# A change to a kernel

A Trainium2 kernel in raw Bass. Each change is traced through the code before it is run; then its result is given, and at the end why.

## The inputs

From the reference program:

~~~python
D_MODEL = 2048
BATCH = 1
SEQ = 256
DEPTH = 2
CHUNK = 64
N_MIXERS = 2
Q_BLOCK = 128
MLA_HEADS = 16
QK_NOPE = 128
QK_ROPE = 64
V_HEAD = 128
Q_LORA = 512
KV_LORA = 512
ROPE_THETA = 10000.0
MLA_QK = QK_NOPE + QK_ROPE
MLA_WIDTH = MLA_HEADS * V_HEAD
MLA_IN = Q_LORA + KV_LORA + QK_ROPE + MLA_WIDTH
ML_HEADS = 8
ML_QK = 128
ML_V = 256
ML_QK_WIDTH = ML_HEADS * ML_QK
ML_WIDTH = ML_HEADS * ML_V
CONV_W = 4
ML_IN = 2 * ML_QK_WIDTH + 2 * ML_WIDTH + 2 * ML_HEADS + ML_WIDTH
ALPHA = (2 * DEPTH) ** 0.25
BETA = (8 * DEPTH) ** -0.25
EPS = 1e-6
DEPTH_2 = 1
HEAD_DIM = 128
N_HEADS_A = D_MODEL // 256
N_KV_A = max(1, N_HEADS_A // 4)
N_HEADS_B = D_MODEL // 256
GRID_W = 64
NA_ROWS = 8
NA_COLS = 16
ROPE_AXIS_DIM = HEAD_DIM // 2
D_FF = -(-(8 * D_MODEL) // (3 * 256)) * 256
NORM_EPS = 1e-6
D_IN = sum(IN_SPLITS)
_drawn_inputs = setup_inputs
def setup_inputs(seed=0):
    out = dict(first_inputs(seed))
    for name, value in second_inputs(seed + 1).items():
        if name != "x":
            out[name + "_2"] = value
    return out
def setup_inputs(seed=0):
    import zlib
    import numpy as np
    out = dict(_drawn_inputs(seed))
    spreads = {}
    factors = {'mla_q_norm': 8.0,
     'mla_kv_norm': 8.0,
     'ml_conv_b': 8.0,
     'ml_head_norm': 8.0,
     'b_ada_2': 3.21,
     'norm1_w_2': 8.0,
     'q_norm_w_2': 8.0,
     'k_norm_w_2': 8.0,
     'nat_rpb_2': 8.0,
     'norm2_w_2': 3.644}
    for name, (base, spread) in spreads.items():
        noise = np.random.default_rng([zlib.crc32(name.encode()), seed]).standard_normal(out[name].shape)
        drawn = base * np.exp(spread * noise) if base else spread * noise
        out[name] = __import__('jax').numpy.asarray(drawn.astype(out[name].dtype))
    for name, factor in factors.items():
        out[name] = (out[name] * factor).astype(out[name].dtype)
    return out
~~~

## The kernel

This version passes the check below. Parts that the changes do not touch are left out, as marked.

~~~python
from contextlib import ExitStack
import concourse.bass as bass
from concourse import mybir
import numpy as np
ALU = mybir.AluOpType
ACT = mybir.ActivationFunctionType
AX_X = mybir.AxisListType.X
F32 = mybir.dt.float32
F32R = mybir.dt.float32r
I32 = mybir.dt.int32
P = 128
SEQ = 256
TOK = SEQ // P
D = 2048
KD = D // P
COLS = 1024
HALF = 512
RING = 4
# ... lines 19 to 29 left out
D_FF = 5632
KF = D_FF // P
FFN_PASSES = D_FF // HALF
# ... lines 33 to 57 left out
B_MERGE = B_VB + 16
B_WO = B_MERGE + 96
B_FFN = B_WO + 32
B_DOWN = B_FFN + 16 * FFN_PASSES
# ... lines 62 to 70 left out
GROUP = {}
LAST_IN_GROUP = {}
FREED = {}
SPLIT_BASE = {}
# ... lines 75 to 80 left out
    GROUP[_name], LAST_IN_GROUP[_name] = _group, _last[_group]
    _last[_group] = _name
    _kind = _who.rstrip("0123456789")
    SPLIT_BASE[_name] = _total[_kind]
# ... lines 85 to 95 left out
for _p in range(FFN_PASSES):
    LAST_BLOCK[f"ffn{_p}"] = B_FFN + 16 * (_p + 1)
BANKS_BEFORE = {_name: 4 * _n for _n, _name in enumerate(
    ("cT", "x1Ta", "x1Tb", "yTa", "yTb", "hTa", "hTb", "mTa", "mTb", "h2Ta", "h2Tb"))}
TURN_COUNT = {}
for _name in GROUP:
# ... lines 102 to 110 left out
N_UNITS = sum(ADA_BESIDE.values()) // KD
def two_block_kernel(nc, positions, x, xT, pack, const, gate_b, qk_norm, rpbT, mla_w_in, mla_w_qb, mla_w_kvb,
# ... lines 113 to 116 left out
    with ExitStack() as ctx:
# ... lines 118 to 124 left out
        XH = at("XH", 48, [P, KD, SEQ], F32R)
        XL = at("XL", 64, [P, KD, SEQ], F32R)
# ... lines 127 to 132 left out
        small_raw = at("small_raw", 128, [P, KD, ROPE])
        small_hi = at("small_hi", 132, [P, KD, ROPE], F32R)
        small_lo = at("small_lo", 136, [P, KD, ROPE], F32R)
# ... lines 136 to 139 left out
        xT_raw = at("xT_raw", 168, [P, KD, SEQ])
# ... lines 141 to 181 left out
        FH = at("FH", 112, [P, KF, SEQ], F32R)
        FL = at("FL", 156, [P, KF, SEQ], F32R)
# ... lines 184 to 186 left out
        tmp = at("tmp", 200, [P, COLS])
        ident = at("ident", 204, [P, P])
# ... lines 189 to 235 left out
        ps = ctx.enter_context(nc.psum_tensor("ps", [P, 8 * HALF], F32))
        w_landed = [sem(f"w_landed{i}") for i in range(RING)]
        hi_ready, lo_ready = sem("hi_ready"), sem("lo_ready")
        block_done = sem("block_done")
        tiles_turned = sem("tiles_turned")
        turn_done = sem("turn_done")
        tile_split = sem("tile_split")
        taps_done = sem("taps_done")
        product_done = sem("product_done")
        freed_sem = {"act": sem("act_freed"), "dve": sem("dve_freed"), "split": tile_split, "taps": taps_done,
                     "product": product_done}
# ... lines 247 to 252 left out
        def ev(name):
            if name not in events:
                events[name] = sem("e_" + name)
            return events[name]
# ... lines 257 to 260 left out
        def bank(S, n):
            return ((n + 4) % 8 if S is A1 else n) * HALF
# ... lines 263 to 267 left out
        def complete(name):
            if name in BANKS_BEFORE:
                return tiles_turned, BANKS_BEFORE[name] + 4
            return (block_done, LAST_BLOCK[name]) if name in LAST_BLOCK else (turn_done, TURN_COUNT[name])
        def grp(name):
            return GROUP[name] * 4 * HALF
        def T(name, tok, w=COLS):
            g = grp(name) + tok * 2 * HALF
            return ps[:, g:g + w]
        def landed(n, j):
            two = max(0, min(n + 1, B_DOWN) - B_FFN)
            two = (two + RING - 1 - j) // RING if two > 0 else 0
            return 16 * (n // RING + 1 + two)
        def acc_part(u):
            vec, part = u // 4, (u % 4) * HALF
            if vec in (2, 5):
# ... lines 284 to 289 stand in the diff
            def rows(w, k):
                return w[bass.ds(k * P, P), :] if not isinstance(k, int) else w[k * P:(k + 1) * P, :]
            def stream(n0, nb, source):
                first = 0
                if n0 == 0:
                    for j in range(RING):
                        dst, src = source(j, j)
                        sp.dma_start(dst, src).then_inc(w_landed[j], 16)
                    for q in range(1, 4):
                        load_x(q)
                    first = 1
                with sp.Fori(first, nb // RING) as g:
                    for j in range(RING):
                        dst, src = source(RING * g + j, j)
                        sp.wait_ge(lo_ready, n0 + RING * g + j - RING + 1)
                        sp.dma_start(dst, src).then_inc(w_landed[j], 16)
# ... lines 306 to 338 left out
            def two_rows(k, j):
                src = pairs[k] if isinstance(k, int) \
                    else pairs[bass.ds(k, 1), :, :, :].rearrange("b p a n -> (b p) a n")
# ... lines 342 to 352 left out
            with sp.Fori(0, FFN_PASSES) as q:
                with sp.Fori(0, KD // RING) as g:
                    for j in range(RING):
                        for part, mat in enumerate((w_gate[0], w_up[0])):
                            sp.wait_ge(lo_ready, 16 * q + (RING * g + (B_FFN + j - RING + 1)))
                            sp.dma_start(raw[:, j, part * HALF:(part + 1) * HALF],
                                         mat[bass.ds((RING * g + j) * P, P), bass.ds(q * HALF, HALF)]) \
                              .then_inc(w_landed[j], 16)
            for q in range(2):
                stream(B_DOWN + KF * q, KF, plain(w_down[0], q * COLS))
# ... lines 363 to 369 left out
        def _(pool):
            def load(name, dst, src):
                pool.dma_start(dst, src).then_inc(ev(name), 16)
# ... lines 373 to 375 left out
            def bcast(dst, row):
                return dst, row.partition_broadcast(P)
            def ada_units(u0, u1):
                def four(u, g, wait):
                    for j in range(RING):
                        if wait:
                            pool.wait_ge(ada_used, 16 * u + (RING * g + (j - RING + 1)))
                        pool.dma_start(ada_raw[:, j, :],
                                       w_ada[0][bass.ds((RING * g + j) * P, P), bass.ds(u * HALF, HALF)]) \
                            .then_inc(ada_landed[j], 16)
                if u0 == 0:
                    four(0, 0, False)
                    with pool.Fori(1, KD // RING) as g:
                        four(0, g, True)
                    u0 = 1
                with pool.Fori(u0, u1) as u:
                    with pool.Fori(0, KD // RING) as g:
                        four(u, g, True)
# ... lines 394 to 398 left out
            load("ident", ident[:, :], cst("ident"))
            load("pos", pos_i[:, :], positions)
            load("inv_freq", inv_freq[:, :], cst("inv_freq"))
            init_acc(0, acc_s[:, :, :].rearrange(flat), 0, 2 * D, 1)
            pool.wait_ge(block_done, 8)
# ... lines 404 to 424 left out
            load("select", select[:, :, :].rearrange(flat), cst("select", 0, 8))
            ada_units(7, 12)
            pool.wait_ge(tile_split, SPLIT_BASE["yTb"] + 8)
            load("rows1", *bcast(row_w[:, :], ln_w[1:2, :]))
            load("rows1", *bcast(row_b[:, :], ln_b[1:2, :]))
            load("tables2", cos2[:, :, :].rearrange(flat), cst("cos"))
            load("tables2", sin2[:, :, :].rearrange(flat), cst("sin"))
# ... lines 432 to 441 left out
            init_acc(2, acc_s[:, :, :].rearrange(flat), 3 * D, 2 * D, 3)
            ada_units(12, 15)
            pool.wait_ge(*complete("g1"))
# ... lines 445 to 449 left out
        def _(act):
# ... lines 451 to 455 left out
            def hi_block(n, j, count):
                act.wait_ge(w_landed[j], count)
                if not isinstance(n, int) or n >= RING:
                    act.wait_ge(block_done, n - RING + 1)
                nc.scalar.copy(hi[:, j, :], raw[:, j, :]).then_inc(hi_ready, 1)
            def first4(n0):
                for j in range(RING):
                    hi_block(n0 + j, j, landed(n0 + j, j))
            def first3(n0):
                for j in range(RING - 1):
                    hi_block(n0 + j, j, landed(n0 + j, j))
            def fourth(n0):
                hi_block(n0 + 3, 3, landed(n0 + 3, 3))
            def rest(n0, nb, g0=1):
                c0 = landed(n0, 0)
                with act.Fori(g0, nb // RING) as g:
                    for j in range(RING):
                        hi_block(RING * g + (n0 + j), j, 16 * g + c0)
            def rest_blocks(n0, b0, b1, before=lambda b: None):
                for b in range(b0, b1):
                    before(b)
                    hi_block(n0 + b, b % RING, landed(n0 + b, b % RING))
            def turn(name):
                act.wait_ge(*complete(name))
                return grp(name)
# ... lines 481 to 497 left out
            def operand_full(names, event, gain, shift):
                for n, name in enumerate(names):
                    g = grp(name)
                    for k in range(8):
# ... lines 502 to 504 left out
                        if kk >= 4 and kk % 2 == 0:
                            act.wait_ge(tile_split, SPLIT_BASE[names[0]] + kk // 2 - 1)
# ... lines 507 to 520 left out
            def attention(S, units, pr, prT, nm, rs, keys, H):
                for i in range(units + 6):
                    if 2 <= i < units + 2:
# ... lines 524 to 529 left out
                        nc.scalar.copy(prT[:, u % 2, 0:nk], ps[:, b:b + nk]).then_inc(S["copied"], 1)
# ... lines 531 to 538 left out
                    if i >= 6 and i % 2 == 0:
                        h = (i - 6) // 2
                        act.wait_ge(S["backed"], h + 1)
                        nc.scalar.copy(H(h), ps[:, bank(S, 7):bank(S, 7) + SEQ]).then_inc(S["hi"], 1)
            for q in range(4):
                act.wait_ge(ev(f"xT{q}"), 16)
                nc.scalar.copy(XH[:, 4 * q:4 * q + 4, :], xT_raw[:, 4 * q:4 * q + 4, :]).then_inc(ev("x_hi"), 1)
# ... lines 546 to 548 left out
            nc.scalar.activation(c_act[:, :], pk[:, PACK["c"][0]:PACK["c"][0] + 16], ACT.Silu).then_inc(ev("c_act"), 1)
# ... lines 550 to 554 left out
            g = turn("c")
            for i in range(4):
                if i >= 2:
                    act.wait_ge(ev("c_squares"), i - 1)
                nc.scalar.activation(tmp[:, (i % 2) * HALF:(i % 2 + 1) * HALF], ps[:, g + i * HALF:g + (i + 1) * HALF],
                                     ACT.Square, accum_out=ss[:, i:i + 1]).then_inc(ev("c_squares"), 1)
            act.wait_ge(ev("small1"), 16)
            nc.scalar.copy(small_hi[:, :, :], small_raw[:, :, :]).then_inc(ev("small_hi"), 1)
            rest(B_Z, 16)
            first4(B_Z + 16)
            each_tok("z0", lambda t: z_tok[:, t, 0:COLS], ACT.Silu)
            act.wait_ge(*complete("kr"))
            nc.scalar.copy(krf[:, :], ps[0:ROPE, grp("kr"):grp("kr") + SEQ]).then_inc(freed_sem["act"], 1)
# ... lines 568 to 570 left out
            each_tok("z1", lambda t: z_tok[:, t, COLS:], ACT.Silu)
            whole("krT", krT[:, :], width=SEQ)
            g = grp("cT")
# ... lines 574 to 580 left out
            whole("qn0", qT[:, 0:8, :].rearrange(flat), MLA_SCALE)
            first4(B_QR)
            whole("qn1", qT[:, 8:16, :].rearrange(flat), MLA_SCALE)
            first4(B_KN)
            each_tok("qr", lambda t: qr_tok[:, t].rearrange(flat), None, MLA_SCALE)
            first4(B_KN + 4)
            first4(B_V)
            whole("kn1", kT[:, 8:16, :].rearrange(flat))
# ... lines 589 to 592 left out
            attention(A1, 32, prob, probT, nmax, rsum, lambda u: P * (1 + u % 2), lambda h: XH[:, h, :])
# ... lines 594 to 603 left out
            def conv_before(q):
                g = grp(("mlq", "mlk")[q])
                def do(b):
# ... lines 607 to 611 left out
                    if 7 <= b < 15:
                        act.wait_ge(taps_done, 8 * q + b - 6)
                        nc.scalar.activation(qkT[:, b - 7, q, :], conv_tmp[:, b - 7, :], ACT.Silu).then_inc(ev("qk"), 1)
                return do
            first4(B_CONV + 16)
            turn("mlq")
            rest_blocks(B_CONV + 16, 4, 16, conv_before(0))
            act.wait_ge(ev("small2"), 32)
            nc.scalar.copy(small_hi[:, :, 0:40], small_raw[:, :, 0:40]).then_inc(ev("small_hi"), 1)
            first4(B_VOZ)
            turn("mlk")
            rest_blocks(B_VOZ, 4, 16, conv_before(1))
# ... lines 624 to 642 left out
            def heads_before(b):
# ... lines 644 to 647 left out
                if b >= 9 and (b - 9) % 4 == 0:
                    h = (b - 9) // 4
                    for tok in range(TOK):
# ... lines 651 to 654 left out
                        nc.scalar.activation(tmp[:, (u % 4) * ML_V:(u % 4 + 1) * ML_V], h_tok[:, h, tok, :], ACT.Square,
                                             accum_out=ss[:, u:u + 1]).then_inc(M2["sq"], 1)
            rest_blocks(B_VOZ + 64, 4, 19, heads_before)
            each_tok("mz0", lambda t: z_tmp[:, t, :], ACT.Silu)
            rest_blocks(B_VOZ + 64, 19, 35, heads_before)
            act.wait_ge(ev("z_used"), 1)
            each_tok("mz1", lambda t: z_tmp[:, t, :], ACT.Silu)
            for name, k0, b0, b1 in (("yTa", 0, 3, 8), ("yTb", 8, 8, 16)):
                for k in range(8):
                    if k % 2 == 0:
                        bank_turned(name, k // 2)
                    o = grp(name) + k * SEQ
                    nc.scalar.mul(XH[:, k0 + k, :], ps[:, o:o + SEQ], col("head_norm", k0 + k)).then_inc(M2["hi"], 1)
                    if k0 == 0 and k == 3:
                        heads_before(37)
                rest_blocks(B_LO, b0, b1)
            first4(B_LO + 16)
            act.wait_ge(ev("toep"), 16)
            nc.scalar.copy(toep_r[:, :], toep[:, :]).then_inc(ev("toep_r"), 1)
            act.wait_ge(ev("rel"), 64)
            nc.scalar.copy(rel_parts[:, :, :], rel[:, :, :]).then_inc(ev("rel_hi"), 1)
            rest(B_LO + 16, 16)
            first4(B_QA)
            for name, kc0, kc1 in (("biasa", 0, 40), ("biasb", 40, GRID_W)):
                g = turn(name)
                for c0 in range(kc0, kc1, 10):
                    n = min(10, kc1 - c0)
                    o = g + (c0 - kc0) // 10 * HALF
                    ins = nc.scalar.copy(na_bias[:, c0:c0 + n].rearrange("p c h i -> p (c h i)"),
# ... lines 684 to 694 left out
            each_tok("qa", lambda t: qa_tok[:, t].rearrange(flat))
            rest(B_KVA, 8)
            first4(B_QB)
            each_tok("kva", lambda t: kva_tok[:, t].rearrange(flat), width=HALF)
            rest(B_QB, 16)
            first4(B_KB)
            whole("qb", qbT[:, :, :].rearrange(flat), HD_SCALE)
            rest(B_KB, 16)
            first4(B_VB)
            whole("kb", kbT[:, :, :].rearrange(flat))
# ... lines 705 to 707 left out
            whole("g1", g_row[:, :])
            whole("qaT", qaT[:, :, :].rearrange(flat), HD_SCALE)
            whole("kaT", kaT[:, :, :].rearrange(flat), width=2 * SEQ)
# ... lines 711 to 723 left out
            for name in ("mTa", "mTb"):
                g = grp(name)
                for k in range(4):
                    k0 = (8 if name == "mTb" else 0) + 2 * k
                    bank_turned(name, k)
                    nc.scalar.copy(XH[:, k0:k0 + 2, :].rearrange(flat), ps[:, g + k * HALF:g + (k + 1) * HALF]) \
                      .then_inc(ev("m_hi"), 1)
                if name == "mTa":
                    rest_blocks(B_WO, 4, 8)
            rest_blocks(B_WO, 8, 16)
            first4(B_WO + 16)
            half_squares(0, "x3", lambda t, q: h_norm[:, t, q * COLS:(q + 1) * COLS])
            rest(B_WO + 16, 16)
            first4(B_FFN)
            whole("g2", g2_row[:, :])
            half_squares(1, "x3", lambda t, q: h_norm[:, t, q * COLS:(q + 1) * COLS])
# ... lines 740 to 776 stand in the diff
            rest(B_DOWN + KF, KF, g0=2)
            half_squares(1, "x4", lambda t, q: xsq[:, 2 * t + q, :])
            act.wait_ge(ev("rms"), 3)
            act.wait_ge(ev("x4_weighted"), 2)
            for tok in range(TOK):
                nc.scalar.mul(X[:, tok, 0:COLS], X[:, tok, 0:COLS], ry[:, tok:tok + 1]).then_inc(ev("result0"), 1)
        @block.vector
        def _(dve):
            own = [0]
            def mark(ins):
                own[0] += 1
                ins.then_inc(s_dve, 1)
                return own[0]
            def after(n):
# ... lines 791 to 793 left out
            def lo_block(n, j):
                dve.wait_ge(hi_ready, n + 1)
                nc.vector.tensor_tensor(lo[:, j, :], raw[:, j, :], hi[:, j, :].bitcast(F32), ALU.subtract) \
                  .then_inc(lo_ready, 1)
# ... lines 798 to 807 left out
            def first4(n0):
                for j in range(RING):
                    lo_block(n0 + j, j)
            def first3(n0):
                for j in range(RING - 1):
                    lo_block(n0 + j, j)
            def rest(n0, nb, name=None, hooks=(), g0=1):
                if name not in ADA_BESIDE and not hooks:
                    with dve.Fori(g0, nb // RING) as g:
                        for j in range(RING):
                            lo_block(RING * g + (n0 + j), j)
                    return
                rest_blocks(n0, RING, nb, nb, name, hooks)
            def rest_blocks(n0, b0, b1, nb, name=None, hooks=(), before=lambda b: None, beside=None):
                name, start = beside or (name, 0)
                nb -= start
                count = ADA_BESIDE.get(name, 0)
                for b in range(b0, b1):
                    before(b)
                    lo_block(n0 + b, b % RING)
                    done = b - start - RING
                    for m in range(count * done // (nb - RING), count * (done + 1) // (nb - RING)):
                        ada_block((ADA_FIRST[name] + m) // KD, (ADA_FIRST[name] + m) % KD)
                    if done < len(hooks):
                        hooks[done]()
            def turn(name):
                dve.wait_ge(*complete(name))
                return grp(name)
# ... lines 836 to 838 left out
            def rsqrt(n, scale, src, event=None):
# ... lines 840 to 843 left out
                for _i in range(3):
# ... lines 845 to 847 left out
                    if event is not None and _i == 2:
# ... lines 849 to 853 left out
            def rotate(out1, out2, x1, x2, c, s, t1, t2):
                mark(nc.vector.tensor_tensor(t1, x1, c, ALU.mult))
                link(nc.vector.tensor_tensor(t2, x2, s, ALU.mult))
                link(nc.vector.tensor_tensor(out1, t1, t2, ALU.subtract))
# ... lines 858 to 860 left out
            def residual(name, q):
                turn(name)
# ... lines 863 to 882 left out
            def split_operand(first, event):
                for k in range(0, KD, 2):
                    src = tmp[:, (k % 4) * SEQ:(k % 4 + 2) * SEQ]
                    h, l = (m[:, k:k + 2, :].rearrange(flat) for m in (XH, XL))
                    dve.wait_ge(ev(event), k // 2 + 1)
                    link(nc.vector.tensor_copy(h, src))
                    nc.vector.tensor_tensor(l, src, h.bitcast(F32), ALU.subtract).then_inc(tile_split, 1)
            def attention(S, units, nm, rs, ri, yt, keys, prepare, gate, H, L):
                inverse = {}
                for i in range(units + 6):
# ... lines 893 to 905 left out
                    if 4 <= i < units + 4:
# ... lines 907 to 912 left out
                        if gate is None:
# ... lines 914 to 920 left out
                    if i >= 7 and i % 2 == 1:
                        h = (i - 7) // 2
                        dve.wait_ge(S["hi"], h + 1)
                        nc.vector.tensor_tensor(L(h), ps[:, bank(S, 7):bank(S, 7) + SEQ], H(h).bitcast(F32),
                                                ALU.subtract) \
# ... lines 926 to 928 left out
            for q in range(4):
                dve.wait_ge(ev("x_hi"), q + 1)
                nc.vector.tensor_tensor(XL[:, 4 * q:4 * q + 4, :], xT_raw[:, 4 * q:4 * q + 4, :],
                                        XH[:, 4 * q:4 * q + 4, :].bitcast(F32), ALU.subtract).then_inc(ev("x_lo"), 1)
# ... lines 933 to 943 left out
            link(nc.vector.tensor_scalar(turns_n[:, :, :], turns_n[:, :, :], magic, None, ALU.subtract))
# ... lines 945 to 972 left out
            nc.vector.tensor_tensor(small_lo[:, :, :], small_raw[:, :, :], small_hi[:, :, :].bitcast(F32),
                                    ALU.subtract).then_inc(ev("small_lo"), 1)
# ... lines 975 to 987 left out
            for k in range(8):
                dve.wait_ge(ev("c_hi"), (k | 1) + 1)
                nc.vector.scalar_tensor_tensor(out=CL[:, k, :], in0=ps[:, g + k * SEQ:g + (k + 1) * SEQ],
                                               scalar=col("q_norm", k) if k < 4 else col("kv_norm", k - 4),
                                               in1=CH[:, k, :].bitcast(F32), op0=ALU.mult, op1=ALU.subtract) \
                  .then_inc(tile_split, 1)
# ... lines 994 to 1067 left out
            nc.vector.tensor_tensor(small_lo[:, :, 0:40], small_raw[:, :, 0:40], small_hi[:, :, 0:40].bitcast(F32),
                                    ALU.subtract).then_inc(ev("small_lo"), 1)
# ... lines 1070 to 1172 left out
            def split_y(name, k0):
                for k in range(8):
                    dve.wait_ge(M2["hi"], k0 + (k | 1) + 1)
                    o = grp(name) + k * SEQ
                    nc.vector.scalar_tensor_tensor(out=XL[:, k0 + k, :], in0=ps[:, o:o + SEQ],
                                                   scalar=col("head_norm", k0 + k),
                                                   in1=XH[:, k0 + k, :].bitcast(F32), op0=ALU.mult, op1=ALU.subtract) \
                      .then_inc(tile_split, 1)
            split_y("yTa", 0)
            lo_block(B_LO + 3, 3)
            rest_blocks(B_LO, 4, 6, 16, "lo0")
# ... lines 1184 to 1186 left out
            rest_blocks(B_LO, 6, 8, 16, "lo0")
            split_y("yTb", 8)
            rest_blocks(B_LO, 8, 16, 16, "lo0")
            first4(B_LO + 16)
            residual("lo0", 0)
            def modulation(name, norm):
                g = turn(name)
# ... lines 1194 to 1200 left out
            nc.vector.tensor_tensor(rel_parts[64:, :, :], rel[64:, :, :], rel_parts[64:, :, :].bitcast(F32),
                                    ALU.subtract).then_inc(ev("rel_parts"), 1)
# ... lines 1203 to 1205 left out
            for tok in range(TOK):
                link(nc.vector.scalar_tensor_tensor(out=X[:, tok, :], in0=X[:, tok, :], scalar=mvar[:, tok, 0:1],
                                                    in1=row_w[:, :], op0=ALU.subtract, op1=ALU.mult))
# ... lines 1209 to 1211 left out
            def rms_rows(n_squares, src):
                dve.wait_ge(ev("x_squares"), n_squares)
                if src is None:
# ... lines 1215 to 1221 left out
            lo_block(B_QA + 3, 3)
# ... lines 1223 to 1227 left out
            def norm_heads(x, heads, which):
                sq = tmp[:, 0:heads * HD].rearrange("p (h e) -> p h e", e=HD)
# ... lines 1230 to 1241 left out
            def rope_heads(x, heads, tok, event):
# ... lines 1243 to 1246 left out
                t = [rope2[:, 0, 0:w].rearrange(sh, h=heads), rope2[:, 1, 0:w].rearrange(sh, h=heads),
                     tmp[:, 0:w].rearrange(sh, h=heads), tmp[:, HALF:HALF + w].rearrange(sh, h=heads)]
# ... lines 1249 to 1255 left out
                def sums():
                    mark(nc.vector.tensor_tensor(x0, t[0], t[1], ALU.subtract))
# ... lines 1258 to 1300 left out
            lo_block(B_MERGE + 3, 3)
# ... lines 1302 to 1316 left out
            for n, name in enumerate(("oa0", "ob0", "oa1", "ob1")):
                n0 = B_MERGE + 72 + 8 * n
                first3(n0) if n == 3 else first4(n0)
                turn(name)
# ... lines 1321 to 1331 left out
                if n < 3:
                    rest(n0, 8, ("ob0", "oa1", "ob1")[n])
            for name in ("mTa", "mTb"):
                g = grp(name)
                for k in range(4):
                    k0 = (8 if name == "mTb" else 0) + 2 * k
                    dve.wait_ge(ev("m_hi"), k0 // 2 + 1)
                    nc.vector.tensor_tensor(XL[:, k0:k0 + 2, :].rearrange(flat), ps[:, g + k * HALF:g + (k + 1) * HALF],
                                            XH[:, k0:k0 + 2, :].rearrange(flat).bitcast(F32), ALU.subtract) \
                      .then_inc(tile_split, 1)
                if name == "mTa":
                    lo_block(B_WO + 3, 3)
                    merge_columns("ob1", 1, first_tok)
                    rest_blocks(B_WO, 4, 8, 16, "wo0")
            def gated_residual(name, q, row, event):
                turn(name)
                for tok in range(TOK):
                    xs = X[:, tok, q * COLS:(q + 1) * COLS]
                    ins = nc.vector.tensor_tensor(tmp[:, :], T(name, tok), row[:, q * COLS:(q + 1) * COLS], ALU.mult)
                    if tok == 0:
                        link(ins)
                    else:
                        free(ins)
                        dve.wait_ge(freed_sem["dve"], FREED[name][1])
                    nc.vector.tensor_tensor(xs, xs, tmp[:, :], ALU.add).then_inc(ev(event), 1)
                    dve.wait_ge(ev(event), 2 * q + tok + 1)
            rest_blocks(B_WO, 8, 16, 16, "wo0")
            first4(B_WO + 16)
            dve.wait_ge(freed_sem["act"], FREED["g1"][1])
            gated_residual("wo0", 0, g_row, "x3")
            rest(B_WO + 16, 16, "wo1")
            first3(B_FFN)
            gated_residual("wo1", 1, g_row, "x3")
            rms_rows(6, None)
# ... lines 1366 to 1402 stand in the diff
            rest_blocks(B_DOWN + KF, 4, 8, KF)
            dve.wait_ge(ev("x_squares"), 8)
            dve.wait_ge(ev("final_row"), 16)
            for tok in range(TOK):
                nc.vector.tensor_tensor(X[:, tok, 0:COLS], X[:, tok, 0:COLS], final_row[:, 0:COLS], ALU.mult) \
                  .then_inc(ev("x4_weighted"), 1)
            rest(B_DOWN + KF, KF, g0=2)
            gated_residual("down1", 1, g2_row, "x4")
            dve.wait_ge(ev("x_squares"), 10)
            link(nc.vector.tensor_tensor(ss[:, 4:6], ss[:, 0:2], ss[:, 2:4], ALU.add))
            rsqrt(TOK, 1.0 / D, ss[:, 4:6], ev("rms"))
            for tok in range(TOK):
                nc.vector.scalar_tensor_tensor(out=X[:, tok, COLS:], in0=X[:, tok, COLS:], scalar=ry[:, tok:tok + 1],
# ... lines 1416 to 1418 left out
        def _(pe):
            mm = nc.tensor.matmul
            def start(name):
                if LAST_IN_GROUP[name] is not None:
                    kind, n = FREED[LAST_IN_GROUP[name]]
                    pe.wait_ge(freed_sem[kind], n)
                return grp(name)
            def done(ins):
                ins.then_inc(turn_done, 1)
            def token_major(name, n0, nb, H, L, need=None, width=COLS, per_block=1, blocks=None,
                            then=lambda b: None):
                b0, b1 = blocks or (0, nb)
                g = start(name) if b0 == 0 else grp(name)
                for b in range(b0, b1):
                    j = b % RING
                    pe.wait_ge(lo_ready, n0 + b + 1)
                    for sub in range(per_block):
                        k = b * per_block + sub
                        if need is not None:
                            pe.wait_ge(*need(k))
                        for tok in range(TOK):
                            xh, xl = (m[:, k, tok * P:(tok + 1) * P] for m in (H, L))
                            for x, w, first in ((xh, hi, k == 0), (xh, lo, False), (xl, hi, False)):
                                for c in range(COLS // per_block // HALF):
                                    o = g + (2 * tok + c) * HALF
                                    c0 = (sub + c) * HALF
                                    ins = mm(ps[:, o:o + HALF], x, w[:, j, c0:c0 + HALF], start=first,
                                             stop=(k == nb * per_block - 1 and x is xl), skip_group_check=True)
                    ins.then_inc(block_done, 1)
                    then(b)
            def feature_block(g, k, j, H, L, first, last):
                for m in range(8):
                    for w, x, lead in ((hi, H, True), (hi, L, False), (lo, H, False)):
                        o = g + m * SEQ
                        ins = mm(ps[:, o:o + SEQ], w[:, j, m * P:(m + 1) * P], x(k),
                                 start=first and lead and m % 2 == 0, stop=last and w is lo, skip_group_check=True)
                ins.then_inc(block_done, 1)
            def feature_major(name, n0, nb, H, L, need=None, per=1):
                g = start(name)
                for j in range(RING):
                    pe.wait_ge(lo_ready, n0 + j + 1)
                    if need is not None:
                        pe.wait_ge(need[0], need[1] + j // per + 1)
                    feature_block(g, j, j, lambda k: H[:, k, :], lambda k: L[:, k, :], j == 0,
                                  nb == RING and j == RING - 1)
                if nb > RING:
                    with pe.Fori(1, nb // RING) as gg:
                        for j in range(RING):
                            pe.wait_ge(lo_ready, RING * gg + (n0 + j + 1))
                            if need is not None:
                                pe.wait_ge(need[0], RING // per * gg + (need[1] + j // per + 1))
                            feature_block(g, RING * gg + j, j, lambda k: H[:, bass.ds(k, 1), :].rearrange(flat),
                                          lambda k: L[:, bass.ds(k, 1), :].rearrange(flat), False, True)
            def small_linear(name, n, count):
                g = start(name)
                pe.wait_ge(ev("small_lo"), count)
                for k in range(KD):
                    for w, x in ((small_hi, XH), (small_hi, XL), (small_lo, XH)):
                        ins = mm(ps[0:n, g:g + SEQ], w[:, k, 0:n], x[:, k, :],
                                 start=(k == 0 and w is small_hi and x is XH),
                                 stop=(k == KD - 1 and w is small_lo), skip_group_check=True)
                done(ins)
            def transposes(name, tiles, waits={}):
                g = start(name)
                for n, (o, src) in enumerate(tiles):
                    if n in waits:
                        pe.wait_ge(*waits[n])
                    ins = nc.tensor.transpose(ps[0:src.shape[1], g + o:g + o + P], src, ident[:, :])
# ... lines 1487 to 1493 left out
            def attention(S, units, pr, prT, yt, keys, operands, values):
                for i in range(units + 6):
# ... lines 1496 to 1506 left out
                    if 2 <= i < units + 2:
# ... lines 1508 to 1512 left out
                        for t in range(keys(u) // P):
                            ins = nc.tensor.transpose(ps[:, b + t * P:b + (t + 1) * P], pr[:, u % 3, t * P:(t + 1) * P],
                                                      ident[:, :])
# ... lines 1516 to 1527 left out
                    if i >= 6 and i % 2 == 0:
# ... lines 1529 to 1532 left out
                        for tok in range(TOK):
                            ins = nc.tensor.transpose(ps[:, bank(S, 7) + tok * P:bank(S, 7) + (tok + 1) * P],
                                                      yt[:, (2 * h + tok) % 4, :], ident[:, :])
                        ins.then_inc(S["backed"], 1)
            pe.wait_ge(ev("ones"), 1)
            token_major("c", B_C, 16, XH, XL, lambda k: (ev("x_lo"), k // 4 + 1))
            token_major("z0", B_Z, 16, XH, XL)
            small_linear("kr", ROPE, 1)
            g = start("krt")
            pe.wait_ge(ev("ident"), 16)
            pe.wait_ge(freed_sem["act"], FREED["kr"][1])
            for tok in range(TOK):
                ins = nc.tensor.transpose(ps[:, g + 2 * tok * HALF:g + 2 * tok * HALF + ROPE],
                                          krf[:, tok * P:(tok + 1) * P], ident[0:ROPE, 0:ROPE])
            done(ins)
            token_major("z1", B_Z + 16, 16, XH, XL)
            transposes("cT", operand_tiles(c_tok, 0))
            pe.wait_ge(ev("k_roped"), 1)
            transposes("krT", [(tok * P, krr_tok[:, tok].rearrange(flat)) for tok in range(TOK)])
            for q in range(2):
                feature_major(f"qn{q}", B_QN + 4 * q, 4, CH, CL, (tile_split, 0))
            token_major("qr", B_QR, 4, CH, CL)
            CHv, CLv = CH[:, 4:8, :], CL[:, 4:8, :]
            for q in range(2):
                feature_major(f"kn{q}", B_KN + 4 * q, 4, CHv, CLv, (tile_split, 4))
            pe.wait_ge(ev("q_roped"), 2)
            transposes("qrT", [(k * SEQ + tok * P, qrr_tok[:, tok, 2 * k:2 * k + 2, :].rearrange(flat))
                               for k in range(8) for tok in range(TOK)])
            for q in range(2):
                token_major(f"v{q}", B_V + 4 * q, 4, CHv, CLv)
            pe.wait_ge(freed_sem["act"], FREED["v0"][1])
            def mla_operands(u):
                h, blk = u // 2, u % 2
                r0 = (h % 2) * ROPE
                t, nk = slice(blk * P, (blk + 1) * P), P * (1 + blk)
# ... lines 1568 to 1570 left out
            token_major("mo0", B_MO, 16, XH, XL, lambda k: (A1["lo"], k + 1))
            token_major("mo1", B_MO + 16, 16, XH, XL)
# ... lines 1573 to 1575 left out
            feature_major("mlq", B_CONV, 16, XH, XL, (tile_split, SPLIT_BASE["x1Ta"]), 2)
            feature_major("mlk", B_CONV + 16, 16, XH, XL)
            token_major("mv0", B_VOZ, 16, XH, XL)
            small_linear("gates", 40, 2)
            for n, name in enumerate(("mv1", "mo_0", "mo_1")):
                token_major(name, B_VOZ + 16 * (n + 1), 16, XH, XL)
            def ada_columns(name, units):
                g = start(name)
                pe.wait_ge(ada_used, 16 * units)
                for vec in range(2):
                    for k in range(KD):
# ... lines 1587 to 1590 left out
            def prepare_heads():
                pe.wait_ge(freed_sem["act"], FREED["mo_1"][1])
                pe.wait_ge(ev("exp_m"), 1)
                for n, src in enumerate((gi, gF)):
                    for tok in range(TOK):
                        o = 6 * HALF + 16 * n + 8 * tok
                        ins = nc.tensor.transpose(ps[:, o:o + 8], src[:, tok * P:(tok + 1) * P], ident[0:8, 0:8])
# ... lines 1598 to 1634 left out
            token_major("mz0", B_VOZ + 64, 16, XH, XL, then=heads_after)
            token_major("mz1", B_VOZ + 80, 16, XH, XL, then=lambda b: heads_after(16 + b))
# ... lines 1637 to 1639 left out
            y_tiles = lambda k: (tile_split, SPLIT_BASE["yTa"] + k + 1)
            token_major("lo0", B_LO, 16, XH, XL, y_tiles, blocks=(0, 6))
            pe.wait_ge(M2["y"], 16)
            transposes("yTb", operand_tiles(oz, 8))
            token_major("lo0", B_LO, 16, XH, XL, y_tiles, blocks=(6, 16))
            token_major("lo1", B_LO + 16, 16, XH, XL)
# ... lines 1646 to 1654 left out
            for name, kc0, kc1 in (("biasa", 0, 40), ("biasb", 40, GRID_W)):
                g = start(name)
                for kc in range(kc0, kc1):
                    o = g + (kc - kc0) // 10 * HALF + (kc - kc0) % 10 * N_A * REL_R
                    c0 = GRID_W - 1 - kc
                    ins = mm(ps[:, o:o + N_A * REL_R], toep_r[:, c0:c0 + P],
                             rel_parts[:, :, :].rearrange(flat), start=True, stop=True, skip_group_check=True)
# ... lines 1662 to 1666 left out
            token_major("qa", B_QA, 16, XH, XL, lambda k: (tile_split, SPLIT_BASE["hTa"] + k // 2 + 1))
            token_major("kva", B_KVA, 8, XH, XL, per_block=2)
            feature_major("qb", B_QB, 16, XH, XL)
            feature_major("kb", B_KB, 16, XH, XL)
            token_major("vb", B_VB, 16, XH, XL)
            pe.wait_ge(ev("qk_roped"), 4)
            ada_row("g1", 12)
# ... lines 1674 to 1676 left out
            def blk_operands(u):
                h, blk = (u % 16) // 2, u % 2
                t = slice(blk * P, (blk + 1) * P)
# ... lines 1680 to 1687 left out
            for n, name in enumerate(("ga0", "ga1", "gb0", "gb1")):
                token_major(name, B_MERGE + 16 * n, 16, XH, XL)
            for n, name in enumerate(("oa0", "ob0", "oa1", "ob1")):
                token_major(name, B_MERGE + 64 + 8 * n, 8, *((yaH, yaL) if n % 2 == 0 else (ybH, ybL)))
            pe.wait_ge(ev("merged"), 2)
            transposes("mTa", operand_tiles(merged, 0))
            m_tiles = lambda k: (tile_split, SPLIT_BASE["mTa"] + k // 2 + 1)
            token_major("wo0", B_WO, 16, XH, XL, m_tiles, blocks=(0, 5))
            pe.wait_ge(ev("merged"), 4)
            transposes("mTb", operand_tiles(merged, 8))
            token_major("wo0", B_WO, 16, XH, XL, m_tiles, blocks=(5, 16))
            token_major("wo1", B_WO + 16, 16, XH, XL)
            ada_row("g2", 24)
            ada_columns("ada2", 20)
# ... lines 1702 to 1734 stand in the diff
    def put(name, value, rows=P):
        o, n = CONST[name]
        c[:rows, o:o + n] = np.asarray(value, np.float32).reshape(rows, n)
    put("ident", np.eye(P))
    put("inv_freq", np.tile(10000.0 ** (-np.arange(0, ROPE, 2) / ROPE), (P, 1)))
    p, t = np.arange(P)[:, None], np.arange(SEQ)[None]
    put("causal", np.where(p <= t, 0.0, NEG))
    qc, kc = (np.arange(P) % GRID_W)[:, None], np.arange(GRID_W)[None]
    start = np.clip(qc - NA_COLS // 2, 0, GRID_W - NA_COLS)
    put("window", np.where((kc >= start) & (kc < start + NA_COLS), 0.0, NEG))
    toep = np.zeros((64, 191))
    for half in range(2):
        for j in range(REL_C):
# ... lines 1748 to 1750 left out
    tok = np.arange(SEQ)
# ... lines 1752 to 1792 left out
~~~

## The check

Each version is built for the chip and then run in the instruction-level simulator with its race detector on. The run must end, and the outputs must be finite and agree with the reference within bounds. A version can fail by a data race, a semaphore race, a deadlock, NaN or inf, wrong values, a read of memory that it has not written, or a refusal by the build. The simulator fills memory that was never written with NaN and refuses most reads of bytes that still belong to an earlier tile.

## Change 1, to the kernel above

~~~diff
--- before.py
+++ after.py
@@ -284,6 +284,8 @@
                 return acc_g[:, part:part + HALF], 1 if vec == 2 else 3
             return acc_s[:, vec % 3, part:part + HALF], 0 if vec < 2 else 2
         flat = "p a b -> p (a b)"
+        def gate_up(g):
+            return ps[:, g:g + 4 * HALF].rearrange("p (t c n) -> p t c n", t=TOK, c=2)
         block = ctx.enter_context(nc.Block())
         @block.sync
         def _(sp):
@@ -740,37 +742,23 @@
             rms_tile(2, 6)
             act.wait_ge(freed_sem["dve"], FREED["ada2"][1])
             operand_full(("h2Ta", "h2Tb"), "h2_full", lambda k: A_col[:, k:k + 1], lambda k: mods[:, 0, k:k + 1])
-            def ffn_blocks(p, g0, g1):
-                def four(g):
-                    for j in range(RING):
-                        hi_block(16 * p + (RING * g + (B_FFN + j)), j, 128 * p + (32 * g + landed(B_FFN, 0)))
-                if g1 - g0 == 1:
-                    four(g0)
-                else:
-                    with act.Fori(g0, g1) as g:
-                        four(g)
-            def ffn_out(p, parity):
-                act.wait_ge(block_done, 16 * p + (B_FFN + 16))
-                if not isinstance(p, int) or p > 0:
-                    act.wait_ge(ev("ffn_lo"), p)
-                g = ((GROUP["ffn0"] + parity) % 2) * 4 * HALF
-                nc.scalar.activation(tmp[:, :], ps[:, g:g + COLS], ACT.Silu).then_inc(ev("ffn_silu"), 1)
-                act.wait_ge(product_done, p + 1)
-                dst = FH[:, 4 * p:4 * p + 4, :] if isinstance(p, int) else FH[:, bass.ds(4 * p, 4), :]
-                nc.scalar.copy(dst, tmp[:, :].rearrange("p (k t) -> p k t", k=4)).then_inc(ev("ffn_hi"), 1)
-            ffn_blocks(0, 1, 4)
-            for s in range(2):
-                ffn_blocks(1 + s, 0, 1)
-                ffn_out(s, s)
-                ffn_blocks(1 + s, 1, 4)
-            with act.Fori(1, (FFN_PASSES - 1) // 2) as i:
-                for s in range(2):
-                    ffn_blocks(2 * i + (1 + s), 0, 1)
-                    ffn_out(2 * i + s, s)
-                    ffn_blocks(2 * i + (1 + s), 1, 4)
-            first4(B_DOWN)
-            ffn_out(FFN_PASSES - 1, 0)
-            rest(B_DOWN, KF)
+            def ffn_silu(p):
+                g = turn(f"ffn{p}")
+                nc.scalar.activation(tmp[:, :].rearrange("p (t n) -> p t n", t=TOK), gate_up(g)[:, :, 0, :],
+                                     ACT.Silu).then_inc(ev("ffn_silu"), 1)
+            def ffn_hi(p):
+                act.wait_ge(ev("ffn_turned"), p + 1)
+                g = grp(f"ffn{p}")
+                nc.scalar.copy(FH[:, 4 * p:4 * p + 4, :].rearrange(flat), ps[:, g:g + COLS]) \
+                  .then_inc(ev("ffn_hi"), 1)
+            rest(B_FFN, 16)
+            for p in range(FFN_PASSES):
+                n0 = B_FFN + 16 * (p + 1)
+                first4(n0)
+                ffn_silu(p)
+                rest_blocks(n0, 4, 8)
+                ffn_hi(p)
+                rest(n0, 16 if p < FFN_PASSES - 1 else KF, g0=2)
             first4(B_DOWN + KF)
             rest_blocks(B_DOWN + KF, 4, 8)
             half_squares(0, "x4", lambda t, q: xsq[:, 2 * t + q, :])
@@ -1366,37 +1354,26 @@
             modulation("ada2", "norm2")
             lo_block(B_FFN + 3, 3)
             split_operand("h2Ta", "h2_full")
-            def ffn_blocks(p, g0, g1):
-                def four(g):
-                    for j in range(RING):
-                        lo_block(16 * p + (RING * g + (B_FFN + j)), j)
-                if g1 - g0 == 1:
-                    four(g0)
-                else:
-                    with dve.Fori(g0, g1) as g:
-                        four(g)
-            def ffn_out(p, parity):
-                g = ((GROUP["ffn0"] + parity) % 2) * 4 * HALF
+            def ffn_product(p):
+                up = gate_up(grp(f"ffn{p}"))[:, :, 1, :]
+                t = tmp[:, :].rearrange("p (t n) -> p t n", t=TOK)
                 dve.wait_ge(ev("ffn_silu"), p + 1)
-                nc.vector.tensor_tensor(tmp[:, :], tmp[:, :], ps[:, g + COLS:g + 2 * COLS], ALU.mult) \
-                  .then_inc(product_done, 1)
+                nc.vector.tensor_tensor(t, t, up, ALU.mult).then_inc(ev("ffn_product"), 1)
+            def ffn_lo(p):
+                g = grp(f"ffn{p}")
                 dve.wait_ge(ev("ffn_hi"), p + 1)
-                sl = (slice(None), slice(4 * p, 4 * p + 4) if isinstance(p, int) else bass.ds(4 * p, 4), slice(None))
-                nc.vector.tensor_tensor(FL[sl], tmp[:, :].rearrange("p (k t) -> p k t", k=4), FH[sl].bitcast(F32),
-                                        ALU.subtract).then_inc(ev("ffn_lo"), 1)
+                nc.vector.tensor_tensor(FL[:, 4 * p:4 * p + 4, :].rearrange(flat), ps[:, g:g + COLS],
+                                        FH[:, 4 * p:4 * p + 4, :].rearrange(flat).bitcast(F32),
+                                        ALU.subtract).then_inc(product_done, 1)
             rest(B_FFN, 16, "ffn0")
-            for s in range(2):
-                ffn_blocks(1 + s, 0, 1)
-                ffn_out(s, s)
-                ffn_blocks(1 + s, 1, 4)
-            with dve.Fori(1, (FFN_PASSES - 1) // 2) as i:
-                for s in range(2):
-                    ffn_blocks(2 * i + (1 + s), 0, 1)
-                    ffn_out(2 * i + s, s)
-                    ffn_blocks(2 * i + (1 + s), 1, 4)
-            first4(B_DOWN)
-            ffn_out(FFN_PASSES - 1, 0)
-            rest(B_DOWN, KF)
+            for p in range(FFN_PASSES):
+                n0 = B_FFN + 16 * (p + 1)
+                nb = 16 if p < FFN_PASSES - 1 else KF
+                first4(n0)
+                ffn_product(p)
+                rest_blocks(n0, 4, 8, nb)
+                ffn_lo(p)
+                rest(n0, nb, g0=2)
             first4(B_DOWN + KF)
             dve.wait_ge(freed_sem["act"], FREED["g2"][1])
             gated_residual("down0", 0, g2_row, "x4")
@@ -1702,33 +1679,23 @@
             pe.wait_ge(ev("h_normed"), 4)
             transposes("h2Ta", operand_tiles(h_norm, 0))
             transposes("h2Tb", operand_tiles(h_norm, 8))
-            def ffn_pass(p, parity, freed=None, tiles=None):
-                g = ((GROUP["ffn0"] + parity) % 2) * 4 * HALF
-                if freed is None:
-                    pe.wait_ge(product_done, p - 1)
-                else:
-                    pe.wait_ge(tile_split, freed)
-                def four(kg, static):
-                    for j in range(RING):
-                        pe.wait_ge(lo_ready, 16 * p + (RING * kg + (B_FFN + j + 1)))
-                        if tiles is not None:
-                            pe.wait_ge(tile_split, 2 * kg + (tiles + j // 2 + 1))
-                        if static:
-                            feature_block(g, j, j, lambda k: XH[:, k, :], lambda k: XL[:, k, :], j == 0, False)
-                        else:
-                            feature_block(g, RING * kg + j, j, lambda k: XH[:, bass.ds(k, 1), :].rearrange(flat),
-                                          lambda k: XL[:, bass.ds(k, 1), :].rearrange(flat), False, True)
-                four(0, True)
-                with pe.Fori(1, KD // RING) as kg:
-                    four(kg, False)
-            base = SPLIT_BASE["h2Ta"]
-            ffn_pass(0, 0, base + 4, base)
-            ffn_pass(1, 1, base + 8)
-            ffn_pass(2, 0)
-            with pe.Fori(1, (FFN_PASSES - 1) // 2) as i:
-                for s in range(2):
-                    ffn_pass(2 * i + (1 + s), 1 - s)
-            token_major("down0", B_DOWN, KF, FH, FL, lambda k: (ev("ffn_lo"), k // 4 + 1))
+            def turn_product(p):
+                pe.wait_ge(ev("ffn_product"), p + 1)
+                g = grp(f"ffn{p}")
+                for f in range(4):
+                    for tok in range(TOK):
+                        o = g + f * SEQ + tok * P
+                        ins = nc.tensor.transpose(ps[:, o:o + P], tmp[:, tok * HALF + f * P:tok * HALF + (f + 1) * P],
+                                                  ident[:, :])
+                ins.then_inc(ev("ffn_turned"), 1)
+            def product_before(p):
+                return lambda b: turn_product(p - 1) if p and b == 5 else None
+            h2_tiles = lambda k: (tile_split, SPLIT_BASE["h2Ta"] + k // 2 + 1)
+            for p in range(FFN_PASSES):
+                token_major(f"ffn{p}", B_FFN + 16 * p, 16, XH, XL, h2_tiles if p == 0 else None,
+                            then=product_before(p))
+            token_major("down0", B_DOWN, KF, FH, FL, lambda k: (product_done, k // 4 + 1),
+                        then=product_before(FFN_PASSES))
             token_major("down1", B_DOWN + KF, KF, FH, FL)
 def shape_constants():
     c = np.zeros((P, N_CONST), np.float32)
~~~

### Trace

1. The hunks in order.
 - Helper `gate_up(g)`: a view of a group's four PSUM banks as (t, c, n).
 - ACT: `ffn_blocks` and `ffn_out` go. `ffn_silu`, `ffn_hi`, `rest(B_FFN, 16)` and a static loop over 11 passes come in. They touch `tmp`, FH, PSUM, `w_landed`, `ffn_silu`, `ffn_turned`, `ffn_hi`.
 - DVE: `ffn_product` and `ffn_lo`; `ffn_product` becomes an event, and `product_done` moves to the FL subtract.
 - PE: `ffn_pass` (feature-major) becomes `token_major`, plus `turn_product` transposes of `tmp` after block 5. `down0` now needs `product_done`.

2. Layout. `token_major` with per_block 1 writes `o = g + (2 * tok + c) * HALF`, so the banks are tok0 gate, tok0 up, tok1 gate, tok1 up. The loader puts `w_gate` at part 0 and `w_up` at part 1 of `raw[:, j, ...]`. `gate_up(g)[:, :, 0, :]` is therefore gate and index 1 is up, each [128, 2, 512]. `tmp` as (t, n) is 1024 wide. The shapes agree.

3. Transposes. Chunk f, token tile tok goes to `g + f * SEQ + tok * P`, from `tmp[:, tok * HALF + f * P : ...]`. The maximum offset is 3*256+128+128 = 1024, so the results fill the first two banks of the group, laid out (k, t) like FH's four slices. Those banks held gate and up of tok0. The overwrite waits on `ffn_product`, which follows `ffn_silu`, so both readers are finished. Input and output are fp32, with fp32 `ident`.

4. Is `tmp` overwritten early? Silu of pass p+1 follows `ffn_hi(p)` on ACT, which waits `ffn_turned >= p + 1`, fired by the last transpose that reads `tmp`. For p=0, the earlier reader of `tmp` is DVE's `split_operand`, with eight `tile_split` increments. PE's pass 0 uses `h2_tiles` up to SPLIT_BASE+8, and `turn("ffn0")` waits for its last block. That closes it.

5. Group reuse. `ffn_lo(p)` increments `product_done` after its PSUM read, which itself waited for `ffn_hi`. The old PE wait before pass p was `product_done >= p - 1`: pass 2 needed 1. The printed `start` waits on the FREED entry of the group's previous user. The FREED lines for these names are left out; the semaphore kind "product" is printed in `freed_sem`.

6. Deadlock around block 5 of pass 1, n0 = B_FFN+16. ACT does hi 0..3, silu(0), then hi 4..7; block 7 needs `block_done >= n0 + 4`. DVE does lo 0..3, product(0), lo 4..7, `ffn_lo(0)`. PE needs lo 5 (`lo_ready >= n0 + 6`), runs block 5, then transposes. ACT's `ffn_hi(0)` follows hi 7, which needs only PE block 3. No cycle appears. The last turn, for pass 10, sits after block 5 of `down0`; FH slices 40 to 43 are needed at k = 40, much later.

7. The removed ACT helper `ffn_blocks` carried a particular landing count: `128 * p + (32 * g + landed(B_FFN, 0))`. Its replacement is the general `rest`, whose printed body is `c0 = landed(n0, 0)` and `hi_block(RING * g + (n0 + j), j, 16 * g + c0)`. Does 16 per trip suffice for FFN blocks? The loader issues two DMAs per block and slot, each `.then_inc(w_landed[j], 16)`, so a slot gains 32 per group of four blocks.

8. Numbers for slot 0, with c0 = `landed(B_FFN, 0)`, which already includes both DMAs of block 0 through `two` = 1. By `landed`, block 4 needs c0+32, block 8 c0+64, block 12 c0+96. The new `rest(B_FFN, 16)` waits c0+16, c0+32, c0+48. The counts are short from the first trip. `rest` itself is not altered by the diff. The other slots have the same shortfall.

9. Trip g=1. Both halves of block 4 are issued by SP once `lo_ready >= B_FFN + 1`, with no wait between the first and second half. Either DMA's increments, or a mixture, can carry `w_landed[0]` to c0+16. The Trainium skill's DMA page says that DMAs through one engine are not ordered in completion, and that two in flight on one semaphore can satisfy a wait before the first has fully landed. Issue order on SP therefore does not fix which increment satisfies this wait.

10. Does another wait cover it? `hi_block` adds only `block_done >= n - 3`, which is PE progress on the slot's previous use, not arrival of data. `nc.scalar.copy(hi[:, j, :], raw[:, j, :])` then reads all 1024 columns, so one half may still be being written: a data race directly behind the wait. At g=2 the wait c0+32 can be met without any of block 8's bytes, so ACT may read the old block 4. Nothing closes this.

11. Passes 1 to 10. `first4(n0)` and `rest_blocks(n0, 4, 8)` use exact `landed` values. `rest(n0, 16, g0=2)` waits c0+32 at g=2 where c0+64 is due, a value already reached by block 4 of that pass, so the same fault repeats in ten more places. For n0 = B_DOWN there is one DMA per block, and 16*g is right.

12. DVE's `lo_block` waits only on `hi_ready`, so its subtract from `raw` inherits the missing arrival. SP's refill waits on `lo_ready`, which can now advance before the earlier DMA into that slot has landed.

13. Weighing. The layout, transposes and queue order hold on the printed lines. The certain fault is ACT's 16-per-trip count on a semaphore that gains 32 per trip. It is met first at the c0+16 wait in `rest(B_FFN, 16)`, which the unordered increments of two DMAs can each satisfy: a semaphore race. The unordered read of `raw` comes immediately after, so a data-race report is the close second. Wrong values would follow only if both went unreported. The forecast is a failure at that wait.

Verdict before the run: it fails with a semaphore race (chance of passing: 3 in 100).

### Result

The version failed with a semaphore race.

~~~text
SemaphoreRace: Activation (I-22174) waits for semaphore $100 w_landed0 >= 1920, which can be met by SP (I-2123) (incremented it to 1920) and also by SP (I-2125) (incremented it to 1936): on hardware the wait may pass after either.
~~~

## Trying a fix

Steps 8 and 9 found it. Activation's 1920 fits c0 + 16 with c0 = 1904; SP's 1920 and 1936 fit block 4's two halves. `rest` must derive its stride from `landed`: 32 inside FFN, 16 elsewhere. This also mends passes 1 to 10.

~~~diff
--- before.py
+++ after.py
@@ -471,7 +471,8 @@
             def rest(n0, nb, g0=1):
                 c0 = landed(n0, 0)
+                step = landed(n0 + RING, 0) - c0
                 with act.Fori(g0, nb // RING) as g:
                     for j in range(RING):
-                        hi_block(RING * g + (n0 + j), j, 16 * g + c0)
+                        hi_block(RING * g + (n0 + j), j, step * g + c0)
             def rest_blocks(n0, b0, b1, before=lambda b: None):
                 for b in range(b0, b1):
~~~

Block 4 now waits for c0 + 32, after both halves, and later FFN trips use the same exact stride. At `B_DOWN` the cap in `landed` leaves 16, as in the earlier phases. No memory or semaphore is added. The remaining risk is a fault that the early stop hid, mainly in the unseen `FREED` counts for the PSUM groups; the printed transpose and product chain looks ordered, so a pass is likely. Chance of passing: 88 in 100.

The patched version passed the check.

The pass confirms that waits at the exact landing count clear the reported race, and no second fault showed in the simulator; the patched version was not run on a chip. The patch cures the fault: all FFN trips now count both halves, and the change gives up nothing. The value c0 = 1904 rests on `B_FFN`, whose chain starts in left-out lines. The passes 1 to 10 share the new stride but were not tested alone.

## Why change 1 failed

The rule comes from the code: a wait's stride per ring trip must equal what the loader adds to that slot. `landed` counts the second FFN DMA through `two`, and the old `ffn_blocks` protected the same loads with `32 * g` and `128 * p`.

A chip could be harmed too: the Trainium skill's DMA page says that DMAs sharing a semaphore may fill a count before one has fully landed, and ACT could then copy `raw` columns not yet written (not run).

The trace in hindsight. The forecast was right, and steps 7 to 9 decided it. The recount holds, and passes 1 to 10 give ten further short loops, each short at g=2 and again at g=3. Step 9 is false in one detail: SP does have a wait between the two halves, since `sp.wait_ge(lo_ready, ...)` stands inside the loop over `part`. It repeats a count already met and does not order the landings, so the conclusion of step 9 stands. Step 5 rested on left-out FREED lines. The stale reads in steps 10 and 11 were not shown by a run, because the check stopped at the first wait; the patched version's stride removes their cause too. Its pass supports steps 2 to 6 in the simulator only.

To carry over. When a loop moves to a shared helper that waits on a DMA semaphore, recount the increments per slot and trip: a load split into two DMAs on one semaphore needs a stride of 32, and a helper written for one DMA waits short.
